# A change to a kernel

A Trainium2 kernel in raw Bass. Each change is traced through the code before it is run; then its result is given, and at the end why.

## The inputs

From the reference program:

~~~python
D_MODEL = 2048
BATCH = 1
SEQ = 256
DEPTH = 2
N_A_LAYERS = DEPTH // 2
N_B_LAYERS = DEPTH - N_A_LAYERS
RMS_EPS = 1e-6
E_A = D_MODEL
POOL_WINDOWS = (2, 4, 8, 16)
N_POOL_GROUPS = len(POOL_WINDOWS)
POOL_GROUP_DIM = E_A // N_POOL_GROUPS
HEAD_DIM = 128
HEADS_PER_GROUP = D_MODEL // HEAD_DIM
DILATED_PAIRS = ((128, 1), (512, 4), (2048, 16))
N_DIL_GROUPS = len(DILATED_PAIRS)
E_B = HEADS_PER_GROUP * HEAD_DIM
ROPE_THETA = 10000.0
NEG_INF = -1e30
N_A_LAYERS_2 = DEPTH // 2
N_B_LAYERS_2 = DEPTH - N_A_LAYERS_2
GM_WIDTH = 2 * D_MODEL
GM_GROUPS = 16
GM_GROUP_DIM = GM_WIDTH // GM_GROUPS
CHUNK = 128
N_HEADS = 16
QK_NOPE_DIM = 128
QK_ROPE_DIM = 64
V_HEAD_DIM = 128
Q_LORA_RANK = 512
KV_LORA_RANK = 512
ATTN_WIDTH = N_HEADS * V_HEAD_DIM
Q_BLOCK = 128
EPS = 1e-6
_drawn_inputs = setup_inputs
def setup_inputs(seed=0):
    out = dict(first_inputs(seed))
    for name, value in second_inputs(seed + 1).items():
        if name != "x":
            out[name + "_2"] = value
    return out
def setup_inputs(seed=0):
    import zlib
    import numpy as np
    out = dict(_drawn_inputs(seed))
    spreads = {}
    factors = {'norm_kv': 3.822,
     'norm_b': 3.725,
     'ada_b_2': 3.884,
     'norm_g_2': 8.0,
     'a_ln_g_2': 8.0,
     'a_ln_b_2': 8.0,
     'a_b_s_2': 3.958,
     'kv_ada_b_2': 8.0,
     'kv_norm_g_2': 8.0,
     'kv_g_kva_2': 23.758,
     'kv_g_kn_2': 24.285,
     'kv_g_kr_2': 27.996,
     'b_g_qa_2': 8.0,
     'b_g_qn_2': 26.569,
     'b_g_qr_2': 30.241}
    for name, (base, spread) in spreads.items():
        noise = np.random.default_rng([zlib.crc32(name.encode()), seed]).standard_normal(out[name].shape)
        drawn = base * np.exp(spread * noise) if base else spread * noise
        out[name] = __import__('jax').numpy.asarray(drawn.astype(out[name].dtype))
    for name, factor in factors.items():
        out[name] = (out[name] * factor).astype(out[name].dtype)
    return out
~~~

## The kernel

This version passes the check below. Parts that the changes do not touch are left out, as marked.

~~~python
from contextlib import ExitStack
import concourse.bass as bass
from concourse import mybir
ALU = mybir.AluOpType
ACT = mybir.ActivationFunctionType
AX_X = mybir.AxisListType.X
F32 = mybir.dt.float32
F32R = mybir.dt.float32r
P = 128
D = 2048
S = 256
NT = S // P
NB = 512
KC = D // P
CPU = 4
EPS = 1e-6
NEG = -1e30
DIL = 3
# ... lines 19 to 24 left out
PRODUCTS = [
# ... lines 26 to 28 left out
    ("uq", 2, 2 * QW, 1), ("z_uq", 18, None, 1), ("out_q", 4, NB, 4),
]
TURNS = [("pool", 8), ("ya", 8), ("xb", 8), ("k", 8), ("q", 32), ("xg", 8),
         ("yg", 16), ("xq", 8), ("ckv", 2), ("kr", 1), ("cq", 2), ("kn", 8), ("uq", 24)]
SMALLS = [("in_b", 80), ("xg", 1), ("gate0", 1), ("in_uz", 16), ("gate1", 1), ("uq", 48)]
def starts(table):
    at, out = 0, {}
# ... lines 36 to 39 left out
BLOCK0 = starts([(name, n) for name, n, _, _ in PRODUCTS])
UNIT0 = starts([(name, n * u) for name, n, _, u in PRODUCTS])
UNITS = sum(n * u for _, n, _, u in PRODUCTS)
TURN0, SMALL0 = starts(TURNS), starts(SMALLS)
HALF = CPU // 2 * NB
X_PIECES = ((0, 1), (1, 2), (2, 4), (4, 8), (8, 12), (12, 16))
X_PIECE_OF = [i for i, (a, b) in enumerate(X_PIECES) for _ in range(a, b)]
def width(n):
    if UNIT0["dkv"] <= n < UNIT0["in_q"]:
        return 288
    if UNIT0["uq"] <= n < UNIT0["z_uq"] or (UNIT0["z_uq"] <= n < UNIT0["out_q"] and (n - UNIT0["z_uq"]) % 6 in (2, 5)):
        return 2 * QW
    return NB
def half_of(a, n, i):
    return a[n % 2][:, i * HALF:i * HALF + CPU // 2 * width(n)]
# ... lines 55 to 57 left out
              6: [("turn", 1), ("scores", 2)], 7: [("weigh", 1)], 8: [("turn", 2), ("scores", 3)],
              9: [("weigh", 2)], 10: [("turn", 3)], 11: [("weigh", 3)]}
def uses_of(head_steps):
    k, out = 0, {}
    for q in range(16):
        for part in head_steps.get(q, ()):
            out[part] = k
# ... lines 65 to 70 stand in the diff
CQ0 = 12
OUT_BLOCKS = (Z_BLOCK0 + 8, UQ_BLOCK0 + 14, Z_BLOCK0 + 10, UQ_BLOCK0 + 16)
assert Z_BLOCK0 % 2 == 0
LATENT_STEPS = {0: [("scores", 0)], 1: [("turn", 0), ("scores", 1)], 2: [("weigh", 0), ("scores", 2), ("turn", 1)],
                3: [("weigh", 1), ("scores", 3), ("turn", 2)], 4: [("weigh", 2), ("turn", 3)], 5: [("weigh", 3)]}
LATENT_USES = {part: k for k, part in enumerate(part for q in range(6) for part in LATENT_STEPS[q])}
def read_out(b0):
# ... lines 78 to 89 left out
assert sum(sum(table.values()) for table in ADA_STEPS) == 32 + ADA_AHEAD
# ... lines 91 to 94 left out
NVEC = sum(n for _, n in VECTORS)
# ... lines 96 to 102 left out
    def did(self, ins):
        ins.then_inc(self.sem, 1)
        self.n += 1
    def wait(self):
        self.eng.wait_ge(self.sem, self.base + self.n)
class Loop:
    def __init__(self, eng, times, chain=None, steps=0):
        self.eng, self.times, self.chain, self.steps = eng, times, chain, steps
# ... lines 111 to 127 left out
def build(nc, x, x_turned, units, ada_units, vectors, tables, masks, pools, rope_2, spatial, norm_row, c_row, ln_rows, g_kr, g_qr, out):
    with ExitStack() as ctx:
# ... lines 130 to 133 left out
        res = sb("res", [P, NT, D])
# ... lines 135 to 137 left out
        xb = [sb("xb_hi", [P, KC, S], F32R), sb("xb_lo", [P, KC, S], F32R)]
        raw = [sb(f"raw{i}", [P, CPU * NB]) for i in range(2)]
        w_hi = [sb(f"w_hi{i}", [P, CPU * NB], F32R) for i in range(2)]
        w_lo = [sb(f"w_lo{i}", [P, CPU * NB], F32R) for i in range(2)]
# ... lines 142 to 150 left out
        ubuf_flat = ubuf[:].rearrange("p t n -> p (t n)")
        rbuf = sb("rbuf", [P, NT, NB])
        rot = ubuf_flat[:, 768:1024]
        small = sb("small", [P, 768])
        soft0, probs_t, tmp = small[:, 0:384], small[:, 384:768], small[:, 0:NB]
        mask = sb("mask", [P, 768])
        cos2, sin2 = (mask[:, a:a + 2 * RD].rearrange("p (t n) -> p t n", t=NT) for a in (384, 512))
        g_rot = mask[:, 640:768].rearrange("p (i n) -> p i n", i=2)
        rows = sb("rows", [P, D])
# ... lines 160 to 168 left out
        mul = sb("mul", [P, 3, KC])
        stat = sb("stat", [P, 88])
        gate_cols = sb("gate_cols", [KC, P])
# ... lines 172 to 175 left out
        weighed = res
        q_t = side_flat[:, NT * NB:].rearrange("p (g s) -> p g s", g=4 * DIL)
# ... lines 178 to 185 left out
        shift_sums = [a[:, 2:4, :].rearrange("p c s -> p (c s)") for a in xb]
        def row_group(g):
            return (rbuf, ubuf)[g // 2 % 2][:, g % 2, :]
        def at_(a, start, n):
            return a[:, start:start + n] if isinstance(start, int) else a[:, bass.ds(start, n)]
        def v(name, c=0, n=1):
            return vec[:, VEC0[name] + c:VEC0[name] + c + n]
        banks = [ctx.enter_context(nc.psum_tensor(f"bank{i}", [P, NB], F32)) for i in range(8)]
        turn_bank, small_bank = banks[4:6], banks[6:8]
        x_in, x_hi, x_split = [sem(f"x_in{t}") for t in range(NT)], sem("x_hi"), sem("x_split")
        x_first = sem("x_first")
        xt_in, first_in = [sem(f"xt_in{i}") for i in range(len(X_PIECES))], [sem(f"first_in{i}") for i in range(2)]
        gain_in, first_hi_done, first_lo_done = sem("gain_in"), sem("first_hi_done"), sem("first_lo_done")
        tab_in, vec_in, mask_in, pool_in, pool_rest_in = (sem(n) for n in ("tab_in", "vec_in", "mask_in", "pool_in", "pool_rest_in"))
        ws_in, g_in, stored = sem("ws_in"), sem("g_in"), sem("stored")
        row_in, row_read = sem("row_in"), sem("row_read")
        gain_ready, root_row = sem("gain_ready"), sem("root_row")
        weighted, squared = sem("weighted"), sem("squared")
        gated = sem("gated")
        last_added = sem("last_added")
# ... lines 206 to 208 left out
        hi_done, lo_done, half_used = sem("hi_done"), sem("lo_done"), sem("half_used")
# ... lines 210 to 217 left out
        act_steps, dve_steps = sem("act_steps"), sem("dve_steps")
        rms_ready = sem("rms_ready")
        xn_ready = sem("xn_ready")
        res_ready = sem("res_ready")
# ... lines 222 to 226 left out
        gate_out, gate_in, tile_done = sem("gate_out"), sem("gate_in"), sem("tile_done")
# ... lines 228 to 240 left out
        def _(sp):
            def load_xt(i):
                a, b = X_PIECES[i]
                sp.dma_start(xt[:, a:b, :], x_turned[:, a:b, :]).then_inc(xt_in[i], 16)
# ... lines 245 to 247 left out
            def load_unit(n0, step=0, j=0):
                src = units[n0] if isinstance(j, int) else units[bass.ds(n0 + step * j, 1)].rearrange("u p n -> (u p) n")
                if n0 >= 2:
                    sp.wait_ge(lo_done, 2 * (n0 - 2) + 2 + 2 * step * j)
                sp.dma_start(raw[n0 % 2][:], src).then_inc(raw_in[n0 % 2], 16)
            def load_ada(m0, step=0, j=0):
                if m0 >= 2:
                    sp.wait_ge(ada_steps, m0 - 1 + step * j)
                src = ada_units[m0] if isinstance(j, int) else ada_units[bass.ds(m0 + step * j, 1)].rearrange("u p n -> (u p) n")
                sp.dma_start(ada_raw[m0 % 2][:], src).then_inc(ada_in[m0 % 2], 16)
            sp.dma_start(raw[0][:, HALF:], units[0][:, HALF:]).then_inc(raw_in[0], 16)
# ... lines 259 to 263 left out
            sp.dma_start(vec[:, KC:], vectors[:, KC:]).then_inc(vec_in, 16)
            load_unit(3)
            sp.dma_start(tab[:], tables).then_inc(tab_in, 16)
            load_unit(4)
            for t in range(NT):
                load_unit(5 + t)
                sp.dma_start(res[:, t, :], x[t * P:(t + 1) * P, :]).then_inc(x_in[t], 16)
            load_unit(7)
            sp.dma_start(pool_tab[:, 0:384], pools[:, 0:384]).then_inc(pool_in, 16)
# ... lines 273 to 276 left out
            sp.dma_start(pool_tab[:, 384:], pools[:, 384:]).then_inc(pool_rest_in, 16)
# ... lines 278 to 287 left out
            sp.dma_start(mask[:], masks).then_inc(mask_in, 16)
# ... lines 289 to 293 left out
            for j, table in enumerate(ADA_STEPS):
                for q in range(SET_UNITS if j < 4 else GATE_UNITS):
                    load_unit(n0)
                    n0 += 1
                    for _ in range(table.get(q, 0)):
                        load_ada(m0)
                        m0 += 1
            with Loop(sp, 7) as j:
# ... lines 302 to 305 left out
            for _ in range(ADA_AHEAD):
                load_unit(n0)
                n0 += 1
            with Loop(sp, (UNIT0["out_g"] + 4 - n0) // 2) as j:
# ... lines 310 to 313 left out
            sp.dma_start(mask[:, 0:640], rope_2).then_inc(mask_in, 16)
            with Loop(sp, (ADA_UNITS - m0) // 2) as j:
# ... lines 316 to 322 left out
            while n0 < UNIT0["in_q"]:
                sp.wait_ge(lo_done, 2 * (n0 - 2) + 2)
                dst, src = (a.rearrange("p (i n) -> p i n", i=2)[:, :, 0:CPU // 2 * width(n0)] for a in (raw[n0 % 2][:], units[n0]))
                sp.dma_start(dst, src).then_inc(raw_in[n0 % 2], 16)
                n0 += 1
            with Loop(sp, (UNITS - n0) // 2) as j:
                for i in range(2):
                    load_unit(n0 + i, 2, j)
            assert (UNITS - n0) % 2 == 0 and (ADA_UNITS - m0) % 2 == 0
            for j in range(3):
# ... lines 333 to 342 stand in the diff
            pool.dma_start(silu_row[:], c_row.to_broadcast([P, D])).then_inc(c_in, 16)
            pool.wait_ge(roped, 1)
            pool.dma_start(rows[:], norm_row.to_broadcast([P, D])).then_inc(row_in, 16)
            pool.wait_ge(squared, 2 * 4)
            pool.dma_start(rows[:], norm_row.to_broadcast([P, D])).then_inc(row_in, 16)
            with Loop(pool, 8) as j:
# ... lines 349 to 352 left out
                pool.dma_start(rows[:, 0:2 * NB], ln_rows[bass.ds(j, 1)].to_broadcast([P, 2 * NB])).then_inc(row_in, 16)
            def load_gates(i, k, free, value):
# ... lines 355 to 358 left out
                pool.dma_start(rows[:], gate_rows[i:i + 1].to_broadcast([P, D])).then_inc(gate_in, 16)
            load_gates(0, SMALL0["gate0"], row_read, 12)
            for i, g in enumerate((g_kr, g_qr)):
                pool.dma_start(g_rot[:, i, :], g.to_broadcast([P, RD])).then_inc(g_in, 16)
            load_gates(1, SMALL0["gate1"], res_ready, 8)
        @block.tensor
        def _(pe):
            def turn_ahead(g0, src, i, groups=8):
# ... lines 367 to 371 left out
            def product(name, b, X, units_of=4, cols=NB, bs=0, us=0, j=0, first_group=None, chunk0=0, ahead=None,
                        qs=None, n0=None, then=None, b0=None, split=None, before=None, mid=None, by_tile=False, first=0, by_chunk=False, ahead_at=0,
                        ends=None, between=None, by_half=False, read=None, first_at=0):
                b0 = BLOCK0[name] + b if b0 is None else b0
                qs = range(units_of) if qs is None else qs
                ends = (0, CPU * units_of - 1) if ends is None else ends
                n0 = UNIT0[name] + b * units_of if n0 is None else UNIT0[name] + n0
                ps = [banks[2 * (b0 % 2) + t] for t in range(NT)]
                if qs[0] == 0:
                    pe.wait_ge(bank_free[b0 % 2], 2 * (b0 // 2) + 2 + bs * j)
                for n, q in enumerate(qs, n0):
# ... lines 383 to 395 left out
                    for cc, t in order:
                        c = CPU * q + cc
                        half, at = cc // 2, cc // 2 * HALF + cc % 2 * cols
                        if by_chunk and c < 2:
                            if t == 0:
                                pe.wait_ge(lo_done if c else first_lo_done, 1)
                        elif cc % 2 == 0 and t == 0:
                            pe.wait_ge(lo_done, 2 * n + half + 1 + 2 * us * j)
                        if by_chunk and t == 0:
                            pe.wait_ge(x_split, c + 1)
                        hi, lo = (w[slot][:, at:at + cols] for w in (w_hi, w_lo))
# ... lines 407 to 418 left out
                        xh, xl = (X[i][:, chunk0 + c, t * P:(t + 1) * P] for i in range(2))
# ... lines 420 to 424 left out
                        if t == NT - 1 and cc % 2:
                            last.then_inc(half_used, 1)
                        elif by_tile and t == 0 and cc == CPU - 1:
                            last.then_inc(tile_done, 1)
# ... lines 429 to 434 left out
            def await_turn_bank(g0, gs=0, j=0):
                pe.wait_ge(turn_free[g0 % 2], g0 // 2 + 1 + gs // 2 * j)
            def turn(g0, pieces, gs=0, j=0, wait=True):
                bank = turn_bank[g0 % 2]
                if wait:
                    await_turn_bank(g0, gs, j)
# ... lines 441 to 447 left out
            def use(k0, ks=0, j=0):
                pe.wait_ge(small_free[k0 % 2], k0 // 2 + 1 + ks // 2 * j)
                return small_bank[k0 % 2]
            def turn_gates(name):
                at = MOD0[name]
                pe.wait_ge(mod_ready, (at + KC) // 4)
                pe.transpose(use(SMALL0[name])[0:KC, 0:P], mod[:, at:at + KC], ident).then_inc(small_done, 1)
# ... lines 455 to 466 left out
            def in_a(j, first):
# ... lines 468 to 475 left out
                for i in range(2):
                    g0 = TURN0["pool"] + i
                    bank = turn_bank[g0 % 2]
                    pe.wait_ge(turn_free[g0 % 2], g0 // 2 + 1 + j)
                    for cc in range(2):
# ... lines 481 to 483 left out
                        last = pe.matmul(bank[:, cc * S + P:(cc + 1) * S], ubuf[:, 1, at:at + P],
                                         at_(pool_tab, 384 * j + S, P), start=False, stop=True, skip_group_check=True)
                    last.then_inc(turned, 1)
            peeled(pe, 4, in_a)
            for j in range(4):
                product("grp", j, xb, units_of=1, first_group=TURN0["pool"] + 2 * j, chunk0=4 * j)
                if j:
                    b0 = BLOCK0["grp"] + j - 1
                    pe.wait_ge(bank_free[b0 % 2], read_out(b0))
                    for i in range(2):
                        turn(TURN0["ya"] + 2 * (j - 1) + i, tiles(rbuf if j % 2 else ubuf, 2 * P * i))
# ... lines 495 to 500 left out
            def turn_residual(g):
                b0 = BLOCK0["out_a"] + g // 2
                pe.wait_ge(bank_free[b0 % 2], read_out(b0))
                turn(TURN0["xb"] + g, tiles(res, 2 * P * g))
# ... lines 505 to 508 left out
            for b in range(4):
                product("out_a", b, xa, first_group=None if b else TURN0["ya"],
                        then=turn_last_gated if b == 0 else lambda q: turn_residual(2 * b - 2 + q) if q < 2 else None)
            def kv(j, first):
                product("kv", 0, xb, bs=2, us=8, j=j, first_group=TURN0["xb"] if first else None,
                        then=turn_last_residual if first else None)
                product("kv", 1, xb, bs=2, us=8, j=j)
                pe.wait_ge(roped, 1 + j)
                for i in range(2):
                    turn(TURN0["k"] + i, tiles(rbuf, 2 * P * i), 2, j)
            peeled(pe, 4, kv)
            k0, g0 = SMALL0["in_b"], TURN0["q"]
            def turn_q(g, j):
                pe.wait_ge(roped, 5 + g + 3 * j)
# ... lines 523 to 529 stand in the diff
                                         at_(keys_flat, (4 * j + h) * S, n), start=True, stop=True)
                    last.then_inc(small_done, 1)
                    k += 1
            def head_part(part, h, j):
                k = k0 + 20 * j + HEAD_USES[part, h]
                if part == "scores":
                    if h == 0:
# ... lines 537 to 540 left out
                elif part == "turn":
                    turn_probs(use(k), probs_ready, 1 + h + 4 * j, ubuf_flat)
                else:
                    weigh(use(k), k0 + 20 * j + HEAD_USES["turn", h], 0, (4 * j + h) * P)
# ... lines 545 to 559 left out
            for j in range(4):
                for b in range(3):
                    product("in_b", 3 * j + b, xa, then=lambda q: set_step(j, 4 * b + q),
                            before=None if j or b else await_rows)
            for b in range(4):
                product("in_b", 12 + b, xa, then=lambda q: set_step(4, 4 * b + q))
# ... lines 566 to 569 left out
            product("out_b", 0, xb, before=await_heads, then=lambda q: turn_heads(3) if q == 1 else None)
# ... lines 571 to 578 left out
            def turn_by_tile(g0, src, at, ready, values):
                for i in range(2):
                    await_turn_bank(g0 + i)
                for t in range(NT):
                    pe.wait_ge(ready, values[t])
                    for i in range(2):
                        for cc in range(2):
                            cols = src[:, t, at + (2 * i + cc) * P:at + (2 * i + cc + 1) * P]
# ... lines 587 to 589 left out
            def turn_last(t):
                b0, g0 = BLOCK0["out_b"] + 3, TURN0["xg"] + 6
                pe.wait_ge(bank_free[b0 % 2], read_out(b0) - 1 + t)
                for i in range(2):
                    if t == 0:
                        await_turn_bank(g0 + i)
                    for cc in range(2):
                        cols = res[:, t, 3 * NB + (2 * i + cc) * P:3 * NB + (2 * i + cc + 1) * P]
# ... lines 598 to 600 left out
            def turn_and_spread():
                turn_last(1)
                bank = use(SMALL0["xg"])
# ... lines 604 to 616 left out
            product("in_v", 0, xa, qs=(1, 2, 3), n0=1, mid=add_shift, first_group=TURN0["xg"],
                    split=lambda g: GROUP_ORDER.index(g) + 1, first=1, first_at=CPU, by_half=True, read=first_read,
                    ends=(CPU, 4 * CPU - 1))
# ... lines 620 to 625 left out
            def in_uz(j, before):
# ... lines 627 to 635 left out
                for t in range(NT):
                    bank = use(k0 + t, 2, j)
# ... lines 638 to 700 left out
            def turn_queries(g, ready, j):
                pe.wait_ge(uq_ready, ready + 2 * j)
                await_turn_bank(g + 1, 6, j)
                turn(g, tiles(rbuf, 0), 6, j)
                turn(g + 1, tiles(rbuf, 2 * P, 1), 6, j, wait=False)
# ... lines 706 to 710 left out
            def latent_step(q, j, before):
                for part, h in LATENT_STEPS[q]:
                    k = k0 + LATENT_USES[part, h]
                    bank = use(k, 12, j)
# ... lines 715 to 726 left out
                    elif part == "turn":
                        turn_probs(bank, exp_ready, 16 + 1 + h + 4 * j, small[:, 128:384])
                    else:
                        weigh(bank, k0 + LATENT_USES["turn", h], 6 * j, (4 * j + h) * P)
# ... lines 731 to 742 left out
            def z_uq(j, before):
                for h in range(2):
                    product("z_uq", None, xa, b0=Z_BLOCK0 + 2, bs=2, us=6, j=j, qs=(2 * h, 2 * h + 1), n0=3 * h,
                            mid=first_queries if before is None else None,
                            then=lambda q: latent_step(3 * h + q, j, before))
                    product("z_uq", None, xb, units_of=1, cols=2 * QW, chunk0=CQ0, b0=UQ_BLOCK0 + 2 + 2 * h, bs=4, us=6,
# ... lines 749 to 752 left out
            product("out_q", 0, xb, b0=OUT_BLOCKS[0], qs=range(3), n0=0, then=lambda q: latent_step(q, 3, 2))
            def last_output(q, cc):
                if q == 2 and cc == 0:
                    k = k0 + LATENT_USES["weigh", 3]
                    weigh(use(k, 12, 3), k0 + LATENT_USES["turn", 3], 6 * 3, (4 * 3 + 3) * P)
                if q == 2 and cc == 2:
                    turn_outputs(3, g0 + 5, 3)
            product("out_q", 1, xb, b0=OUT_BLOCKS[1], qs=range(3), n0=3, mid=last_output,
                    then=lambda q: latent_step(3 + q, 3, 2) if q < 2 else None)
            def await_outputs(q):
                for g in (TURN0["uq"] + 22, TURN0["uq"] + 23):
                    pe.wait_ge(turn_free[g % 2], g // 2 + 2)
            for b in range(2):
# ... lines 766 to 772 stand in the diff
            def hi_half(n0, i, us=0, j=0):
                if i == 0:
                    act.wait_ge(raw_in[n0 % 2], 16 * (n0 // 2 + 1) + 8 * us * j)
                if n0 >= 2:
                    act.wait_ge(half_used, 2 * (n0 - 2) + i + 1 + 2 * us * j)
                act.activation(half_of(w_hi, n0, i), half_of(raw, n0, i), ACT.Copy).then_inc(hi_done, 1)
            def split_hi(n0, us=0, j=0):
                if n0 >= UNITS:
# ... lines 781 to 783 left out
            def after(name, b, bs=0, us=0, j=0, units_of=4, skip=0):
# ... lines 785 to 787 left out
                act.wait_ge(half_used, 2 * (n0 + units_of) + 2 * us * j)
                b0 = BLOCK0[name] + b
                return b0 % 2, [banks[2 * (b0 % 2) + t] for t in range(NT)]
# ... lines 791 to 794 left out
            def hi_of(g0, dst, scale=None, bias=None, gs=0, j=0):
                act.wait_ge(turned, g0 + 1 + gs * j)
                for cc in range(2):
                    src = turn_bank[g0 % 2][:, cc * S:(cc + 1) * S]
# ... lines 799 to 805 left out
            def copy_turned(g0, dst, rows=P, scale=None, n=2 * S, gs=0, j=0):
                act.wait_ge(turned, g0 + 1 + gs * j)
                src = turn_bank[g0 % 2][0:rows, 0:n]
# ... lines 809 to 844 left out
            def copy_probs(k0, ks=0, j=0):
                act.wait_ge(small_done, k0 + 1 + ks * j)
                act.activation(probs_t, small_bank[k0 % 2][:, 0:384], ACT.Copy).then_inc(small_free[k0 % 2], 1)
            def chunk(X, c):
                return X[0][:, c, :] if isinstance(c, int) else X[0][:, bass.ds(c, 1), :].rearrange("p c s -> p (c s)")
            def first_hi(i):
                act.wait_ge(first_in[i], 16)
                at = slice(i * NB, (i + 1) * NB)
                act.activation(w_hi[0][:, at], raw[0][:, at], ACT.Copy).then_inc(hi_done if i else first_hi_done, 1)
# ... lines 854 to 861 left out
            act.dma_start(vec[:, 0:KC], vectors[:, 0:KC]).then_inc(gain_in, 16)
# ... lines 863 to 892 left out
            def in_a(j, first):
                par, ps = after("in_a", 0, us=8, j=j, skip=4 * first)
# ... lines 895 to 898 left out
                for t in range(NT):
                    act.activation(ubuf[:, t, :], ps[t][:], ACT.Copy, scale=stat[:, 4 + t:5 + t]).then_inc(bank_free[par], 1)
# ... lines 901 to 905 left out
                par, ps = after("in_a", 1, us=8, j=j, skip=4 * first)
# ... lines 907 to 918 left out
            def raw_group(g):
                act.wait_ge(turned, TURN0["xb"] + g + 1)
                bank = turn_bank[(TURN0["xb"] + g) % 2]
                for cc in range(2):
                    act.activation(chunk(xb, 2 * g + cc), bank[:, cc * S:(cc + 1) * S], ACT.Copy, scale=v("norm_kv", 2 * g + cc))
                act.activation(side_flat[:, 2 * g * S:2 * (g + 1) * S], bank[:], ACT.Copy).then_inc(hi_turned, 1)
# ... lines 925 to 950 left out
            act.dma_start(held, res[:]).then_inc(spilled, 16)
            def kv(j, first):
                only_split("kv", 0, 8, j, skip=2 * first)
                par, ps = after("kv", 1, us=8, j=j)
# ... lines 955 to 972 left out
            def take_gate(b):
                act.wait_ge(half_used, 2 * (UNIT0["in_b"] + 4 * SET_UNITS + 4 * b + 4))
# ... lines 975 to 977 left out
                for t in range(NT):
                    act.activation(rbuf[:, t, :], banks[2 * par + t][:], ACT.Silu, scale=stat[:, 4 + t:5 + t])                        .then_inc(bank_free[par], 1)
# ... lines 980 to 1000 left out
            for j in range(5):
                for q in range(SET_UNITS if j < 4 else GATE_UNITS):
                    set_step(j, q)
                    if j == 0 and q == 2:
                        act.wait_ge(root_row, 1)
                        act.activation(rows[:], rows[:], ACT.Sqrt, bias=eps).then_inc(root_row, 1)
            def square_weighted(b, t, into):
                act.wait_ge(weighted, 2 * b + t + 1)
                act.activation(rbuf[:, t, :], rbuf[:, t, :], ACT.Square, accum_out=into).then_inc(squared, 1)
# ... lines 1010 to 1016 left out
            def scaled_group(g):
                act.wait_ge(turned, TURN0["xg"] + g + 1)
                bank = turn_bank[(TURN0["xg"] + g) % 2]
# ... lines 1020 to 1024 left out
            for q in range(16):
                if q == 0:
                    act.wait_ge(gated, 4)
                    act.dma_start(res[:], held).then_inc(reloaded, 16)
# ... lines 1029 to 1063 left out
            def read_first(t):
                act.wait_ge(half_used if t else tile_done, 2 * (UNIT0["in_v"] + 1) if t else 2)
# ... lines 1066 to 1069 left out
            for p, g in enumerate(GROUP_ORDER):
                if p == 6:
                    act.wait_ge(half_used, 2 * (UNIT0["in_v"] + 1))
# ... lines 1073 to 1085 left out
                elif p == 2:
                    hi_half(UNIT0["in_v"] + 2, 1)
                    act.wait_ge(half_used, 2 * (UNIT0["out_b"] + 16))
# ... lines 1089 to 1115 left out
            def in_v(j, first):
                for b in range(2):
# ... lines 1118 to 1121 left out
                    par, ps = after("in_v", b, us=8, j=j, skip=first * (1 if b else 4))
# ... lines 1123 to 1131 left out
            def copy_gates(k):
                act.wait_ge(small_done, k + 1)
                act.activation(gate_cols[:], small_bank[k % 2][0:KC, 0:P], ACT.Copy).then_inc(small_free[k % 2], 1)
# ... lines 1135 to 1138 left out
            def in_uz(j, before):
                par, ps = after("in_uz", 0, us=8, j=j)
                k = SMALL0["in_uz"] + 1
                act.wait_ge(small_free[k % 2], small_read(k) - 1 + j)
                for t in range(NT):
                    act.activation(ubuf[:, t, :], ps[t][:], ACT.Gelu_apprx_tanh).then_inc(bank_free[par], 1)
# ... lines 1145 to 1147 left out
                par, ps = after("in_uz", 1, us=8, j=j)
                for t in range(NT):
                    act.activation(rbuf[:, t, :], ps[t][:], ACT.Silu).then_inc(bank_free[par], 1)
# ... lines 1151 to 1156 left out
            for half in range(2):
                for b in range(4):
                    n0 = UNIT0["out_g"] + 16 * half + 4 * b
                    for q in range(3 if half and b == 3 else 4):
                        split_hi(n0 + 2 + q)
                        if half == 1 and b and q == 1:
                            act.wait_ge(res_ready, 4 + b)
# ... lines 1164 to 1177 left out
            for t in range(NT):
                act.wait_ge(res_ready if t else last_added, 8 if t else 1)
# ... lines 1180 to 1188 left out
            for g in range(8):
# ... lines 1190 to 1192 left out
                act.activation(turned_rows(g), turn_bank[at % 2][:], ACT.Copy).then_inc(turn_free[at % 2], 1)
# ... lines 1194 to 1199 left out
            for q in range(4):
                split_hi(n0 + q)
                late_modulated(q)
                if q == 1:
                    act.wait_ge(half_used, 2 * n0)
                    par, ps = BLOCK0["dkv"] % 2, [banks[2 * (BLOCK0["dkv"] % 2) + t] for t in range(NT)]
                    for t in range(NT):
                        act.activation(ubuf[:, t, 0:288], ps[t][:, 0:288], ACT.Copy).then_inc(bank_free[par], 1)
# ... lines 1208 to 1211 left out
            act.wait_ge(half_used, 2 * UNIT0["in_q"])
            par = (BLOCK0["dkv"] + 1) % 2
            ps = [banks[2 * par + t] for t in range(NT)]
            for t in range(NT):
                steps.did(act.activation(ubuf[:, t, 288:NB], ps[t][:, 0:224], ACT.Copy))
                act.activation(small[:, t * RD:(t + 1) * RD], ps[t][:, 224:288], ACT.Copy).then_inc(bank_free[par], 1)
# ... lines 1218 to 1226 left out
            par, ps = after("in_q", 0, skip=2)
            act.wait_ge(rows_split, 8 + 8)
            for t in range(NT):
                steps.did(act.activation(rbuf[:, t, :], ps[t][:], ACT.Copy))
                act.activation(junk[t], ps[t][:], ACT.Square, accum_out=stat[:, 18 + t:19 + t]).then_inc(bank_free[par], 1)
# ... lines 1232 to 1244 left out
            def take_gates(b0, n, at, bs=0, us=0, j=0):
                act.wait_ge(half_used, 2 * n + 2 * us * j)
# ... lines 1247 to 1251 left out
            def ukv(b, j):
                par, ps = after("ukv", b, us=2, j=j, units_of=1)
# ... lines 1254 to 1284 left out
            def queries(b0, n, freed, bs=0, us=0, gs=0, j=0):
                act.wait_ge(half_used, 2 * (n + 1) + 2 * us * j)
# ... lines 1287 to 1358 left out
        def _(dve):
            steps = Chain(dve, dve_steps)
            def lo_half(n0, i, us=0, j=0):
                dve.wait_ge(hi_done, 2 * n0 + i + 1 + 2 * us * j)
                dve.tensor_tensor(half_of(w_lo, n0, i), half_of(raw, n0, i), half_of(w_hi, n0, i), ALU.subtract)\
                    .then_inc(lo_done, 1)
# ... lines 1365 to 1388 left out
            def after(name, b, us=0, j=0, units_of=4, ada=None, ms=8, then=None, skip=0):
                splits(name, b, us, j, units_of, ada, ms, then, skip)
                n0 = UNIT0[name] + b * units_of
                dve.wait_ge(half_used, 2 * (n0 + units_of) + 2 * us * j)
# ... lines 1393 to 1401 left out
            def lo_of(g0, X, c0, hi_count, scale=None, shift=None, free=True, gs=0, hs=0, j=0):
# ... lines 1403 to 1408 left out
                for cc in range(2):
                    src, hi, lo = turn_bank[g0 % 2][:, cc * S:(cc + 1) * S], chunk(X, 0, c0 + cc), chunk(X, 1, c0 + cc)
# ... lines 1411 to 1442 left out
            def more_rows(b):
                at = slice(b * NB, (b + 1) * NB)
                for t in range(NT):
                    dve.tensor_scalar(side[:, t, at], res[:, t, at], stat[:, 4 + t:5 + t], None, ALU.mult).then_inc(rows_begun, 1)
# ... lines 1447 to 1470 left out
            def add_gated(b0, gates, blocks, at):
                dve.wait_ge(gate_in, 16 * gates)
                if blocks:
                    dve.wait_ge(res_ready, blocks)
# ... lines 1475 to 1478 left out
                for t in range(NT):
                    cols = at_(res[:, t, :], at, NB)
                    last = dve.tensor_tensor(cols, cols, rbuf[:, t, :], ALU.add)
                last.then_inc(res_ready, 1)
            def add_last_out():
# ... lines 1484 to 1487 left out
                dve.wait_ge(res_ready, 7)
                for t in range(NT):
                    dve.wait_ge(half_used if t else tile_done, 2 * (n0 + 4) if t else 3)
# ... lines 1491 to 1493 left out
                    dve.tensor_tensor(res[:, t, 3 * NB:], res[:, t, 3 * NB:], rbuf[:, t, :], ALU.add)\
                        .then_inc(res_ready if t else last_added, 1)
# ... lines 1496 to 1506 left out
            def first_lo(i):
                dve.wait_ge(hi_done if i else first_hi_done, 1)
                at = slice(i * NB, (i + 1) * NB)
                dve.tensor_tensor(w_lo[0][:, at], raw[0][:, at], w_hi[0][:, at], ALU.subtract)\
                    .then_inc(lo_done if i else first_lo_done, 1)
# ... lines 1512 to 1554 left out
            for j in range(4):
                par, ps = after("grp", j, units_of=1, ada=8 * ADA0["out_a"] - 4 + j,
# ... lines 1557 to 1568 left out
            def add_block_a(b):
                b0 = BLOCK0["out_a"] + b
                dve.wait_ge(half_used, 2 * (UNIT0["out_a"] + 4 * b + 4))
# ... lines 1572 to 1604 left out
            def kv(j, first):
                par, ps = after("kv", 0, us=8, j=j, ada=8 * ADA0["kv"], skip=2 * first)
                dve.wait_ge(turned, TURN0["k"] + 2 * j)
                rope(ps, BLOCK0["kv"], 2, j, ((0, 0), (0, S)))
                splits("kv", 1, 8, j, ada=8 * ADA0["kv"] + 4,
                       then={0: lambda: rope(ps, BLOCK0["kv"], 2, j, ((1, 0), (1, S))),
# ... lines 1611 to 1617 left out
                                                        op0=ALU.mult, op1=ALU.subtract)
                last.then_inc(xa_ready, 1)
            peeled(dve, 4, kv, steps, 5)
            dve.wait_ge(mask_in, 16)
            diagonal = mask[:].rearrange("p (g k n) -> p g k n", g=DIL, k=2)[:, :, 1, :]
            k0, g0 = SMALL0["in_b"], TURN0["q"]
# ... lines 1624 to 1632 stand in the diff
                for i in (1, 2):
                    dve.wait_ge(small_free[(k + i) % 2], small_read(k + i))
                dve.tensor_reduce(stat[:, 48:49], soft0, AX_X, ALU.max)
                steps.did(dve.tensor_reduce(stat[:, 49:50], ubuf_flat[:, 0:768], AX_X, ALU.max))
                steps.wait()
                dve.tensor_scalar(stat[:, 50:52], stat[:, 48:50], -SCALE_1, None, ALU.mult).then_inc(scores_ready, 1)
            def add_groups(h, j):
                dve.wait_ge(exp_ready, h + 1 + 4 * j)
                dve.tensor_tensor(soft0[:, 0:P], soft0[:, 0:P], soft0[:, P:2 * P], ALU.add)
                steps.did(dve.tensor_tensor(ubuf_flat[:, 0:S], ubuf_flat[:, 0:S], ubuf_flat[:, S:2 * S], ALU.add))
                steps.wait()
                dve.tensor_tensor(soft0[:, 0:P], soft0[:, 0:P], soft0[:, 2 * P:3 * P], ALU.add)
                dve.tensor_tensor(ubuf_flat[:, 0:S], ubuf_flat[:, 0:S], ubuf_flat[:, 2 * S:3 * S], ALU.add)
                dve.reciprocal(stat[:, 54:56], stat[:, 52:54]).then_inc(probs_ready, 1)
            def take_out(h, k, j):
                dve.wait_ge(probs_ready, h + 1 + 4 * j)
                dve.wait_ge(small_done, k + 1)
                for t in range(NT):
                    at = (4 * j + h) * P
                    last = dve.tensor_scalar(weighed[:, t, at:at + P], small_bank[k % 2][:, t * P:(t + 1) * P],
                                             stat[:, 54 + t:55 + t], None, ALU.mult)
                last.then_inc(small_free[k % 2], 1)
            def rope_query(j, g, pieces):
                n = 3 * j + g
                b0 = BLOCK0["in_b"] + n
                dve.wait_ge(half_used, 2 * (UNIT0["in_b"] + 4 * n + 4))
                dve.wait_ge(turned, g0 + 2 * n)
                rope([banks[2 * (b0 % 2) + t] for t in range(NT)], b0, 0, 0, pieces)
            def apply_gate(b):
# ... lines 1662 to 1664 left out
                for t in range(NT):
                    last = dve.tensor_tensor(heads_out[:, t, :], weighed[:, t, b * NB:(b + 1) * NB], rbuf[:, t, :], ALU.mult)
# ... lines 1667 to 1710 left out
            for j in range(5):
                for q in range(SET_UNITS if j < 4 else GATE_UNITS):
# ... lines 1713 to 1716 left out
                    if j == 0 and q == 1:
                        dve.wait_ge(row_in, 16)
                        dve.tensor_tensor(rows[:], rows[:], rows[:], ALU.mult).then_inc(root_row, 1)
            def add_tile(b, t):
                b0 = BLOCK0["out_b"] + b
                dst = res[:, t, b * NB:(b + 1) * NB]
                dve.tensor_tensor(dst, dst, banks[2 * (b0 % 2) + t][:], ALU.add).then_inc(bank_free[b0 % 2], 1)
# ... lines 1724 to 1753 left out
            for q in range(16):
                if q == 2:
# ... lines 1756 to 1758 left out
                    dve.tensor_tensor(mul[:, 0, :], mul[:, 0, :], v("norm_f", 0, KC), ALU.mult).then_inc(gain_ready, 1)
# ... lines 1760 to 1773 left out
                if q % 4 == 3:
                    if q == 3:
                        dve.wait_ge(reloaded, 16)
                    for t in range(NT):
                        if q == 15 and t == 0:
                            dve.wait_ge(tile_done, 1)
                        else:
                            dve.wait_ge(half_used, 2 * (n0 + q + 1))
# ... lines 1782 to 1832 left out
            def split_rows(X, c, n):
# ... lines 1834 to 1844 left out
                hi, lo = (X[i][:, c:c + 2, :].rearrange("p c s -> p (c s)") for i in range(2))
                steps.did(dve.tensor_copy(hi, src))
                steps.wait()
                dve.tensor_tensor(lo, src, hi, ALU.subtract).then_inc(rows_split, 1)
            def in_v(j, first):
                for b in range(2):
                    par, ps = after("in_v", b, us=8, j=j, ada=8 * ADA0["in_v"] + 4 * b, skip=3 * first * (b == 0),
                                    then={3: lambda: take_ada(ADA0["in_v"], j=j)} if b else None)
                    if first and b == 0:
                        for t in range(NT):
                            dve.tensor_tensor(vmix[:, t, 0:NB], ps[t][:], vmix[:, t, 0:NB], ALU.add).then_inc(bank_free[par], 1)
# ... lines 1856 to 1868 left out
                for t in range(NT):
                    cols = at_(res[:, t, :], NB * j, NB)
# ... lines 1871 to 1884 left out
            def in_uz(j, before, last_half):
                k0 = SMALL0["in_uz"]
                cols = bass.ds(NB * j, NB)
                par, ps = after("in_uz", 0, us=8, j=j, ada=8 * ADA0["in_uz"])
# ... lines 1889 to 2090 left out
            for q in range(6):
                latent_step(q, UNIT0["out_q"], 3, 2, False)
            for b in range(4):
                if b < 2:
                    split_lo(UNIT0["out_q"] + 8 + b)
                else:
                    splits("out_q", b)
# ... lines 2098 to 2112 stand in the diff
    at = np.arange(S)
    tab = np.zeros((P, NTAB), f32)
    tab[:, 0:128] = np.eye(P)
    tab[:, 128:256] = 1
    tab[:, 256:384] = np.triu(np.ones((P, P)))
    tab[:, TAB0["eps"]] = EPS
    def rotary(dim):
# ... lines 2120 to 2122 left out
        both = np.concatenate([c, c], 1), np.concatenate([-s, s], 1)
# ... lines 2124 to 2139 left out
def kernel(**inputs):
# ... lines 2141 to 2144 left out
    def units(w, cols, chunks):
        k, n = w.shape
        u = w.reshape(k // (P * chunks), chunks, P, n // cols, cols).transpose(3, 0, 2, 1, 4)
        return u.reshape(-1, P, chunks * cols)
    def padded(u):
        halves = u.reshape(len(u), P, 2, -1)
        return np.pad(halves, ((0, 0), (0, 0), (0, 0), (0, HALF - halves.shape[3]))).reshape(len(u), P, CPU * NB)
# ... lines 2152 to 2156 left out
    out_b, out_q = units(a["w_out_b"][0], NB, CPU), units(a["b_w_out_2"][0], NB, CPU)
# ... lines 2158 to 2202 left out
~~~

## The check

Each version is built for the chip and then run in the instruction-level simulator with its race detector on. The run must end, and the outputs must be finite and agree with the reference within bounds. A version can fail by a data race, a semaphore race, a deadlock, NaN or inf, wrong values, a read of memory that it has not written, or a refusal by the build. The simulator fills memory that was never written with NaN and refuses most reads of bytes that still belong to an earlier tile.

## Change 1, to the kernel above

~~~diff
--- before.py
+++ after.py
@@ -65,6 +65,7 @@
             k += 3 if part[0] == "scores" else 1
     return out
 HEAD_USES = uses_of(HEAD_STEPS)
+LAST_PIECES = ((0, 0, NB), (1, 0, S), (1, S, NB))
 SET_UNITS, GATE_UNITS = 12, 16
 GATE_BLOCK0 = BLOCK0["in_b"] + 12
 Z_BLOCK0, UQ_BLOCK0 = BLOCK0["uq"], BLOCK0["uq"] + 1
@@ -333,10 +334,10 @@
                 sp.wait_ge(res_ready, 8 + j + 1)
                 sp.dma_start(out.rearrange("(t p) n -> p t n", p=P)[:, :, j * NB:(j + 1) * NB],
                              res[:, :, j * NB:(j + 1) * NB]).then_inc(stored, 16)
-            for t in range(NT):
-                sp.wait_ge(res_ready if t else last_added, 8 + 4 if t else 2)
-                sp.dma_start(out[t * P:(t + 1) * P, 3 * NB:], res[:, t, 3 * NB:]).then_inc(stored, 16)
-            sp.wait_ge(stored, 5 * 16)
+            for i, (t, a, b) in enumerate(LAST_PIECES):
+                sp.wait_ge(last_added, 2 + i)
+                sp.dma_start(out[t * P:(t + 1) * P, 3 * NB + a:3 * NB + b], res[:, t, 3 * NB + a:3 * NB + b]).then_inc(stored, 16)
+            sp.wait_ge(stored, 6 * 16)
         @block.gpsimd
         def _(pool):
             pool.wait_ge(lo_done, 2 * 6 + 1)
@@ -523,7 +524,7 @@
                 for i in range(2):
                     turn(g0 + 6 * j + 2 * g + i, tiles(rbuf, 2 * P * i))
             def scores_1(h, k, j):
-                for t, groups in ((0, (0, 1, 2)), (1, (0, 1)), (1, (2,))):
+                for t, groups in ((1, (2,)), (1, (0, 1)), (0, (0, 1, 2))):
                     bank, n = use(k), (t + 1) * P
                     for i, g in enumerate(groups):
                         last = pe.matmul(bank[:, i * n:(i + 1) * n], q_t[:, 4 * g + h, t * P:(t + 1) * P],
@@ -766,7 +767,19 @@
                 product("out_q", b, xb, b0=OUT_BLOCKS[b], qs=(3,), n0=6 + b, before=await_outputs)
             product("out_q", 2, xb, b0=OUT_BLOCKS[2])
             product("out_q", 3, xb, b0=OUT_BLOCKS[3], qs=range(3), n0=12)
-            product("out_q", 3, xb, b0=OUT_BLOCKS[3], qs=(3,), n0=15, by_tile=True)
+            def last_unit():
+                n, ps = UNITS - 1, [banks[2 * (OUT_BLOCKS[3] % 2) + t] for t in range(NT)]
+                for t, a, b in LAST_PIECES:
+                    for cc in range(CPU):
+                        at = cc * NB
+                        if t == 0 and cc % 2 == 0:
+                            pe.wait_ge(lo_done, 2 * n + cc // 2 + 1)
+                        hi, lo = (w[n % 2][:, at + a:at + b] for w in (w_hi, w_lo))
+                        xh, xl = (xb[i][:, KC - CPU + cc, t * P:(t + 1) * P] for i in range(2))
+                        for k, (l, r) in enumerate(((xh, hi), (xh, lo), (xl, hi))):
+                            last = pe.matmul(ps[t][:, a:b], l, r, start=False, stop=cc == CPU - 1 and k == 2, skip_group_check=a > 0)
+                    last.then_inc(tile_done, 1)
+            last_unit()
         @block.scalar
         def _(act):
             steps = Chain(act, act_steps)
@@ -1624,9 +1637,9 @@
             def mask_scores(k):
                 ps = [small_bank[(k + i) % 2] for i in range(3)]
                 for i, (dst, src, m) in enumerate((
-                        (soft0.rearrange("p (g n) -> p g n", g=DIL), ps[0][:, 0:384].rearrange("p (g n) -> p g n", g=DIL), diagonal),
+                        (ubuf_flat[:, 512:768], ps[0][:, 0:256], mask[:, 512:768]),
                         (ubuf_flat[:, 0:512], ps[1][:], mask[:, 0:512]),
-                        (ubuf_flat[:, 512:768], ps[2][:, 0:256], mask[:, 512:768]))):
+                        (soft0.rearrange("p (g n) -> p g n", g=DIL), ps[2][:, 0:384].rearrange("p (g n) -> p g n", g=DIL), diagonal))):
                     dve.wait_ge(small_done, k + i + 1)
                     dve.tensor_tensor(dst, src, m, ALU.add).then_inc(small_free[(k + i) % 2], 1)
             def maxima(k):
@@ -2098,15 +2111,13 @@
                 if b < 3:
                     dve.wait_ge(half_used, 2 * (UNIT0["out_q"] + (7, 8, 12)[b]))
                     add_gated(OUT_BLOCKS[b], 2, 8 + b, b * NB)
-            for t in range(NT):
-                if t:
-                    dve.wait_ge(half_used, 2 * UNITS)
-                else:
-                    dve.wait_ge(tile_done, 4)
-                steps.did(dve.tensor_tensor(rbuf[:, t, :], banks[2 * (OUT_BLOCKS[3] % 2) + t][:], rows[:, 3 * NB:], ALU.mult))
+            for i, (t, a, b) in enumerate(LAST_PIECES):
+                cols = res[:, t, 3 * NB + a:3 * NB + b]
+                dve.wait_ge(tile_done, 4 + i)
+                steps.did(dve.tensor_tensor(rbuf[:, t, a:b], banks[2 * (OUT_BLOCKS[3] % 2) + t][:, a:b], rows[:, 3 * NB + a:3 * NB + b],
+                                            ALU.mult))
                 steps.wait()
-                dve.tensor_tensor(res[:, t, 3 * NB:], res[:, t, 3 * NB:], rbuf[:, t, :], ALU.add)\
-                    .then_inc(res_ready if t else last_added, 1)
+                dve.tensor_tensor(cols, cols, rbuf[:, t, a:b], ALU.add).then_inc(last_added, 1)
 def constants():
     import numpy as np
     f32 = np.float32
~~~

### Trace

1. Diff inventory, in order.
 - `LAST_PIECES = ((0, 0, NB), (1, 0, S), (1, S, NB))`: (tile, first column, end column).
 - Sync queue: three tail stores instead of two. They wait on `last_added` 2, 3, 4; `stored` total goes from 80 to 96.
 - `scores_1`: order of the three score groups reversed, over `small_bank`, `small_done`, `q_t`, `keys_flat`.
 - Tensor engine tail: the last `product("out_q", 3, ..., by_tile=True)` becomes `last_unit`, with three `tile_done` increments and no `half_used` increment.
 - `mask_scores`: sources and destinations of `ps[0]` and `ps[2]` swapped.
 - Vector tail: loop over `LAST_PIECES`, waits `tile_done` 4, 5, 6, increments `last_added`.

2. Store hunk. `last_added` gets 1 in `add_last_out` (t = 0), met by `act.wait_ge(res_ready if t else last_added, 8 if t else 1)`. The tail then raises it to 2, 3, 4, all from the Vector queue, each on the finishing add. The waits `2 + i` are 2, 3, 4. Column slices for j = 0..2 wait on `res_ready` 9, 10, 11, which `add_gated` supplies; value 12 is no longer produced, and its printed waiter is gone too. DMAs into `stored` number 3 + 3 = 6, so 96 is the exact full sum. The pieces cover tile 0 columns 1536:2048 and tile 1 columns 1536:1792 and 1792:2048, with no overlap. Counts agree.

3. Does the score reversal keep producer and consumer matched? Use k now holds t = 1, group 2, n = 256: 256 columns. Use k+1 holds t = 1, groups 0 and 1: 512 columns. Use k+2 holds t = 0, groups 0..2, n = 128: 384 columns. The reader takes `ps[0][:, 0:256]` into `ubuf_flat[:, 512:768]`, `ps[1][:]` into 0:512, and `ps[2][:, 0:384]` into `soft0`. Shapes and masks match, with `diagonal` following `soft0`.

4. Is `soft0` complete before its reduction, now that it is written last? `maxima` waits for `small_free[(k + i) % 2]` at `small_read(k + i)` for i = 1, 2. Uses k and k+2 share a parity, so the k+2 value includes use k, and each increment rides on a mask add. All three writes are therefore complete. The maxima feed the same columns: 48 from `soft0`, 49 from `ubuf_flat`.

5. Could the earlier `ubuf_flat` write overtake the preceding head's transposes? At q = 6 and q = 8 the table gives `("turn", 1), ("scores", 2)` and `("turn", 2), ("scores", 3)`. The Trainium skill states that matmuls start and complete in program order, so `small_done` at k+1 already covers the transposes. For `q_t`, the old first use already read groups 0, 1 and 2, so readiness had to precede it. The waits before `q_t` is rewritten for the next set are in left-out lines and are not guessed at.

6. Does `last_unit` address the right operands? n = UNITS − 1 is `UNIT0["out_q"] + 15`. `half_of` puts halves at HALF = 1024 and width is 512, so `at = cc * NB` gives 0, 512, 1024, 1536, equal to the old `cc // 2 * HALF + cc % 2 * cols`. Chunks are KC − CPU + cc = 12..15, equal to c = 4·3 + cc. The piece with t = 0 waits on `lo_done` 2n+1 and 2n+2; both tile 1 pieces follow it in queue order, so weights are present. Every matmul has `start=False`, adding to columns the first twelve chunks already wrote. Sums are numerically right.

7. Who relied on the removed `half_used` increments? The removed Vector wait `2 * UNITS` was the printed one. The remaining waits for `out_q` units are at (7, 8, 12), all from units before the last. No printed wait is stranded. `tile_done`: `if q == 15 and t == 0` uses 1, `read_first` 2, `add_last_out` 3; the new pieces reach 4, 5, 6. No deadlock appears.

8. Group flags: `stop` falls on the last matmul of each piece, and the third piece, which follows the stop of columns 0:256 in its bank, has `skip_group_check=a > 0`. The second piece continues the open group. Printed lines show no refusal.

9. What separates the Vector read of one piece from the Tensor write of the next? The banks are `banks[2 * (OUT_BLOCKS[3] % 2) + t]`. Piece 0 is in the t = 0 bank; pieces 1 and 2 are both in the t = 1 bank, columns 0:256 (bytes 0–1023) and 256:512 (bytes 1024–2047) of one 2 KiB bank, all 128 partitions.
 - After piece 0, `tile_done` = 4: Vector reads the t = 0 bank while Tensor writes the t = 1 bank. Different banks, clean.
 - After piece 1, `tile_done` = 5: Vector passes `wait_ge(tile_done, 5)` and reads `banks[...+1][:, 0:256]`. Tensor goes straight on to twelve matmuls into columns 256:512 of that bank. For t = 1 the loop has no wait at all, since `pe.wait_ge` is guarded by `t == 0`.
 - After piece 2, `tile_done` = 6: Tensor is finished and the last read is safe.
 So the middle read and the third piece's writes are unordered in the same bank and the same four quadrants.

10. Do disjoint columns excuse this? The Trainium skill's PSUM page says no: a Tensor write against a Vector read in one bank × quadrant raises the collision error even on disjoint columns, and its rule is to guard by bank, not address. The old code split only by t, one bank per tile, and waited for all of the unit before reading the t = 1 bank.

11. Can timing hide it? Vector first multiplies and adds 512 columns of piece 0, during which Tensor does the twelve matmuls of piece 1. The third piece then occupies another twelve matmuls, while the 256-column read starts once both earlier jobs are over. Overlap is likely, and no semaphore excludes it on any schedule.

12. The score reversal, semaphore totals and arithmetic close on printed lines. What remains is the same-bank access of the last two pieces, unordered by construction. The forecast is a PSUM bank conflict reported as a data race in the closing unit.

Verdict before the run: it fails with a data race (chance of passing: 22 in 100).

### Result

The version failed with a data race.

~~~text
PsumBankConflict: PSUM bank conflict (core 0): DVE READ(bank3) and the earlier PE WRITE(bank3) both use PSUM bank 3, partitions 0-31, and nothing orders them: the earlier instruction is PE instruction #9366 and engine DVE is only synchronized with PE instructions through #9354.
Prior Instruction I-9361 :  PE Matmult out=[dt.float32@bank3_set+256:[[512, 128], [1, 256]]] in=[dt.float32r@w_hi1_set+1792:[[2048, 128], [1, 256]], dt.float32r@xb_lo_set+3968:[[4096, 128], [1, 128]]] start_tensor_calc=False stop_tensor_calc=True tile_size=(128, 128) tile_position=(0, 0)  update:S[tile_done]++1
Current Instruction I-16749 : DVE TensorTensor wait:S[tile_done]>=5 out=[dt.float32@rbuf_set+512:[[1024, 128], [1, 256]]] in=[dt.float32@bank3_set:[[512, 128], [1, 256]], dt.float32@rows_set+1536:[[2048, 128], [1, 256]]] op=AluOpType.mult  update:S[dve_steps]++1
~~~

## Trying a fix

Step 9 found it: `tile_done` 5 covers PE #9354, while #9366, twelve matmuls later, is the third piece's last write to `bank3_set+256`. DVE reads `bank3_set` unordered with it. Vector must wait for 6 before either tile 1 read; this keeps the split arithmetic and stores.

~~~diff
--- before.py
+++ after.py
@@ -2114,5 +2114,5 @@
             for i, (t, a, b) in enumerate(LAST_PIECES):
                 cols = res[:, t, 3 * NB + a:3 * NB + b]
-                dve.wait_ge(tile_done, 4 + i)
+                dve.wait_ge(tile_done, 6 if t else 4)
                 steps.did(dve.tensor_tensor(rbuf[:, t, a:b], banks[2 * (OUT_BLOCKS[3] % 2) + t][:, a:b], rows[:, 3 * NB + a:3 * NB + b],
                                             ALU.mult))
~~~

At `tile_done` 6 all matmuls into bank 3 are finished, so both tile 1 reads are ordered, and tile 0 still starts at 4 in another bank. Tensor waits for nothing from this loop, so no cycle appears; `last_added` still reaches 2, 3, 4. The remaining risk is a check on the accumulation group of columns 256:512 or on the three stores, neither reached in that run. It weighs little. Chance of passing: 90 in 100.

The patched version passed the check.

The run confirms that with the wait at 6 for both tile 1 pieces the whole program passes; the patched version was not run on a chip. The patch cures the fault and keeps the three pieces and stores, but gives up reading piece 1 during piece 2's matmuls. "Vector must wait for 6" is too strong: keeping the third piece's whole accumulation in another bank would also meet the rule. "neither reached in that run" is unsupported for the first store, whose `last_added` increment precedes I-16749 in the Vector queue. It is too broad for the group of columns 256:512 as well: the message names that piece's closing matmul as the earlier write, so only the later read of those columns was still to come.

## Why change 1 failed

The deciding rule is the one that step 10 takes from the Trainium skill's PSUM page: keep engines apart by bank × quadrant, not by address. Before the change, `dve.wait_ge(half_used, 2 * UNITS)` protected the unsplit tile 1 read.

A chip would be harmed wherever the accesses overlap: that page says that colliding readers mostly get wrong data. The overlap itself was not run.

The trace in hindsight. The forecast was right. Steps 9 and 10 decided it and hold. Step 5's `q_t` inference, that "readiness had to precede it", rested on left-out waits, since the old first use read only tile 0 columns of `q_t`. Step 7's list of remaining waits leaves out the `half_used` waits of `hi_half`; they reach at most 2 * (UNITS - 2), so they never need the last unit and its conclusion stands. Step 11's timing is an estimate; the message shows only missing order. The patched version keeps the score reversal, the group flags of step 8 and the store counts of step 2, and it passed, so those doubts are settled for the check.

To carry over. When a matmul tail is cut into column pieces so that VectorE can read one piece early, check that no later piece is still written to the same PSUM bank and quadrant; disjoint columns do not separate them.
